# A change to a kernel

A Trainium2 kernel in Tile. Each change is traced through the code before it is run; then its result is given, and at the end why.

## The inputs

From the reference program:

~~~python
D_MODEL = 2048
BATCH = 1
SEQ = 1024
DEPTH = 1
D_MIX = D_MODEL
RWKV_W = D_MIX // 2
HGRN_W = D_MIX - RWKV_W
RWKV_HEAD = 64
RWKV_HEADS = RWKV_W // RWKV_HEAD
HGRN_EXPAND = 128
HGRN_HEADS = HGRN_W // HGRN_EXPAND
HGRN_DV = HGRN_W // HGRN_HEADS
DECAY_LORA = 96
A_LORA = 96
CHUNK = 64
NORM_EPS = 1e-6
LNX_EPS = 64e-5
N_RWKV_COLS = 4 * RWKV_W + DECAY_LORA + A_LORA
N_HGRN_COLS = 4 * HGRN_W
N_IN = N_RWKV_COLS + N_HGRN_COLS
kernel_name = "hymba_rwkv7_hgrn2_layer"
_first_inputs = setup_inputs
_narrow_inputs = setup_inputs
_drawn_inputs = setup_inputs
def setup_inputs(seed: int = 0) -> dict:
    key = jax.random.key(seed)
    ks = jax.random.split(key, 20)
    f32 = jnp.float32
    nrm = lambda k, s, sc: (jax.random.normal(k, s, f32) * sc)
    return {
        "x": nrm(ks[0], (BATCH, SEQ, D_MODEL), 1.0),
        "norm_g": 1.0 + nrm(ks[1], (DEPTH, D_MODEL), 0.02),
        "w_in": nrm(ks[2], (DEPTH, D_MODEL, N_IN), D_MODEL ** -0.5),
        "mu": jax.random.uniform(ks[3], (DEPTH, N_RWKV_COLS), f32, 0.0, 1.0),
        "w0": jax.random.uniform(ks[4], (DEPTH, RWKV_W), f32, -4.0, 0.0),
        "w2": nrm(ks[5], (DEPTH, DECAY_LORA, RWKV_W), 0.1),
        "a0": nrm(ks[6], (DEPTH, RWKV_W), 0.1),
        "a2": nrm(ks[7], (DEPTH, A_LORA, RWKV_W), 0.1),
        "k_k": 0.85 + nrm(ks[8], (DEPTH, RWKV_W), 0.02),
        "k_a": 1.0 + nrm(ks[9], (DEPTH, RWKV_W), 0.02),
        "r_k": nrm(ks[10], (DEPTH, RWKV_HEADS, RWKV_HEAD), 0.1),
        "lnx_w": 1.0 + nrm(ks[11], (DEPTH, RWKV_W), 0.02),
        "lnx_b": nrm(ks[12], (DEPTH, RWKV_W), 0.01),
        "hgrn_norm_g": 1.0 + nrm(ks[13], (DEPTH, HGRN_W), 0.02),
        "lb_param": nrm(ks[14], (DEPTH + 1, HGRN_W), 0.1),
        "w_out": nrm(ks[15], (DEPTH, D_MIX, D_MODEL), D_MIX ** -0.5),
        "final_g": 1.0 + nrm(ks[16], (D_MODEL,), 0.02),
    }
def setup_inputs(seed=0):
    import zlib
    import numpy as np
    out = dict(_first_inputs(seed))
    spreads = {}
    factors = {'a0': 4.554,
     'k_k': 8.0,
     'k_a': 8.0,
     'lnx_w': 8.0,
     'lnx_b': 8.0,
     'hgrn_norm_g': 7.459,
     'final_g': 2.899}
    for name, (base, spread) in spreads.items():
        noise = np.random.default_rng([zlib.crc32(name.encode()), seed]).standard_normal(out[name].shape)
        drawn = base * np.exp(spread * noise) if base else spread * noise
        out[name] = __import__('jax').numpy.asarray(drawn.astype(out[name].dtype))
    for name, factor in factors.items():
        out[name] = (out[name] * factor).astype(out[name].dtype)
    return out
def setup_inputs(seed=0):
    out = dict(_narrow_inputs(seed))
    wider = {'k_k': 11.39,
     'k_a': 3.76,
     'lnx_w': 5.09,
     'lnx_b': 10.34,
     'hgrn_norm_g': 4.25,
     'final_g': 3.26}
    for name, times in wider.items():
        mean = out[name].mean()
        out[name] = (mean + times * (out[name] - mean)).astype(out[name].dtype)
    return out
def setup_inputs(seed=0):
    import zlib
    import numpy as np
    out = dict(_drawn_inputs(seed))
    spreads = {}
    factors = {}
    for name, (base, spread) in spreads.items():
        noise = np.random.default_rng([zlib.crc32(name.encode()), seed]).standard_normal(out[name].shape)
        drawn = base * np.exp(spread * noise) if base else spread * noise
        out[name] = __import__('jax').numpy.asarray(drawn.astype(out[name].dtype))
    for name, factor in factors.items():
        out[name] = (out[name] * factor).astype(out[name].dtype)
    return out
~~~

## The kernel

This version passes the check below. Parts that the changes do not touch are left out, as marked.

~~~python
import math
from functools import partial
from contextlib import ExitStack
import numpy as np
import concourse.bass as bass
import concourse.tile as tile
from concourse import mybir
F32 = mybir.dt.float32
F32R = mybir.dt.float32r
U8 = mybir.dt.uint8
AF = mybir.ActivationFunctionType
ALU = mybir.AluOpType
AX = mybir.AxisListType
P = 128
T = 1024
D = 2048
W = 1024
HT = 512
NK = D // P
NP = 8
LORA = 96
KS = 8
C0 = math.exp(-0.5)
NORM_EPS = 1e-6
LNX_EPS = 64e-5
# ... lines 26 to 31 left out
CID, CBU, CPB, CPK, CBO, CO2, CRS, CIQ, NCST = 0, 128, 256, 512, 768, 896, 898, 1410, 1666
LEVELS = (1, 2, 4, 8, 16, 32)
def shape_constants():
    c = np.zeros((P, NCST), np.float32)
    p = np.arange(P)
    c[:, CID : CID + P] = np.eye(P)
    hs, ss = (p // 32) % 2, 32 * (p // 64) + p % 32
    c[:, CBU : CBU + P] = hs[:, None] == (p // 64)[None, :]
    t = np.arange(64)
    for base, s in ((CPB, ss), (CPK, p % 64)):
        le = s[:, None] <= t[None, :]
        lt = s[:, None] < t[None, :]
        c[:, base : base + 256] = np.concatenate([le, lt, lt, le], axis=1)
    c[:, CBO : CBO + P] = (p // 64)[:, None] == (p // 64)[None, :]
    c[:, CO2 : CO2 + 2] = (p // 64)[:, None] == np.arange(2)[None, :]
    c[:, CRS : CRS + HT] = (np.arange(HT) % 64 != 0)[None, :]
    q = p // 32
    iq = np.arange(8)[None, :, None] + 8 * q[:, None, None] == np.arange(32)[None, None, :]
    c[:, CIQ : CIQ + 256] = iq.reshape(P, 256)
    m = np.zeros((P, P + 64 * len(LEVELS)), np.float32)
    m[:, :P] = np.eye(P)
    u = np.arange(64)
    for l, b in enumerate(LEVELS):
        lo = 2 * b * (u // b)
        m[:, P + 64 * l : P + 64 * (l + 1)] = (p[:, None] >= lo) & (p[:, None] < lo + b)
    return c, m
class Layer:
    def __init__(self, ctx, tc):
        self.tc, self.nc = tc, tc.nc
        self.sq = self.nc.sync
        self.cp = ctx.enter_context(tc.tile_pool(name="const", bufs=1))
        self.ps = ctx.enter_context(tc.tile_pool(name="ps", bufs=1, space=bass.MemoryType.PSUM))
        self.dr = ctx.enter_context(tc.tile_pool(name="dr", bufs=1, space=bass.MemoryType.DRAM))
    def constants(self, cst, msk, vecs):
        nc, cp = self.nc, self.cp
        self.cst = cp.tile([P, CIQ], F32, name="cst")
        self.csrc = cst
        self.msk = cp.tile([P, P + 64 * len(LEVELS)], U8, name="msk")
        self.vec = cp.tile([P, NVEC], F32, name="vec")
# ... lines 71 to 73 left out
        self.ident = self.cst[:, CID : CID + P]
        self.mhalf = cp.tile([P, 8], F32, name="mhalf")
        nc.vector.memset(self.mhalf, -0.5)
        v = self.vec
        self.omu = cp.tile([P, 34], F32, name="omu")
        nc.vector.tensor_scalar(self.omu[:, 0:32], v[:, VMU : VMU + 32], -1.0, 1.0, op0=ALU.mult, op1=ALU.add)
        nc.vector.tensor_scalar(self.omu[:, 32:34], v[:, VMWD : VMWD + 2], -1.0, 1.0, op0=ALU.mult, op1=ALU.add)
        self.hw0 = cp.tile([P, NP], F32, name="hw0")
        self.ha0 = cp.tile([P, NP], F32, name="ha0")
        self.hka = cp.tile([P, NP], F32, name="hka")
        self.oka = cp.tile([P, NP], F32, name="oka")
        self.hhn = cp.tile([P, NP], F32, name="hhn")
# ... lines 86 to 89 left out
        mx = cp.tile([P, NP], F32, name="lbmx")
        e = cp.tile([P, 2, NP], F32, name="lbe")
# ... lines 92 to 97 left out
        lb = cp.tile([P, NP], F32, name="lb")
        nc.vector.tensor_tensor(lb, e[:, 0, :], mx, op=ALU.mult)
        self.fm = cp.tile([P, NP], F32, name="fm")
        self.fc = cp.tile([P, NP], F32, name="fc")
        nc.vector.tensor_scalar(self.fm, lb, -0.5, 0.5, op0=ALU.mult, op1=ALU.add)
        nc.vector.tensor_tensor(self.fc, lb, self.fm, op=ALU.add)
    def scan_state(self, ctx):
        nc = self.nc
        self.sp = ctx.enter_context(self.tc.tile_pool(name="scan", bufs=1))
        sp = self.sp
        mf = sp.tile([P, P + 64 * len(LEVELS)], F32, name="mf", tag="PB")
        nc.sync.dma_start(out=mf, in_=self.msrc)
        nc.gpsimd.tensor_copy(self.msk, mf)
        self.rstate = [self.dr.tile([P, P], F32, name=f"rstate{i}") for i in range(NP)]
        self.hstate = [self.dr.tile([P, P], F32, name=f"hstate{i}") for i in range(NP)]
        self.carry = sp.tile([P, 34], F32, name="carry")
        self.AT = sp.tile([P, 4, P], F32, name="AT")
        self.Ep = sp.tile([P, 8, 65], F32, name="Ep")
        self.Bb = sp.tile([P, 8, P], F32, name="Bb")
        self.Kb = sp.tile([P, 8, P], F32, name="Kb")
        self.Vt = sp.tile([P, 8, P], F32, name="Vt")
        self.TT = sp.tile([P, 8, P], F32, name="TT")
        self.Pb = sp.tile([64, 8, 64], F32, name="Pb")
        self.Xh = sp.tile([64, 8, 64], F32, name="Xh")
        for t in (self.AT, self.Bb, self.Kb, self.Vt, self.TT, self.Pb, self.Xh):
            nc.gpsimd.memset(t, 0.0)
        nc.gpsimd.memset(self.Ep[:, :, 0:1], 1.0)
    def psum(self, tag, bufs):
        return self.ps.tile([P, 512], F32, name=tag, tag=tag, bufs=bufs)
    def pg(self):
        return self.psum("g", 2)
    def pm(self):
        return self.psum("m", 3)
    def pc(self):
        return self.psum("c", 3)
    def tmp(self, name, bufs=1, n=HT, parts=P, tag=None):
        return self.sp.tile([parts, n], F32, name=name, tag=tag or name, bufs=bufs)
    def col_tile(self, name):
        return self.ap.tile([P, HT + 1], F32, name=name, tag="a", bufs=AB)
    def shifted(self, dst, ps, col, mu, half, rows=P):
        nc = self.nc
        s = self.col_tile("shift")
        nc.scalar.activation(s[:rows, 1:], ps[:rows, :], AF.Copy, scale=mu[:rows])
        if half == 0:
            nc.gpsimd.memset(s[:rows, 0:1], 0.0)
            nc.gpsimd.tensor_copy(self.carry[:rows, col : col + 1], s[:rows, HT : HT + 1])
        else:
            nc.gpsimd.tensor_copy(s[:rows, 0:1], self.carry[:rows, col : col + 1])
        nc.vector.scalar_tensor_tensor(
            dst, ps[:rows, :], self.omu[:rows, col : col + 1], s[:rows, 0:HT], op0=ALU.mult, op1=ALU.add
        )
    def rwkv_evac(self, which, i, half, ps):
        nc = self.nc
        mu = self.vec[:, VMU + 8 * which + i : VMU + 8 * which + i + 1]
        t = self.col_tile(("r_", "k_", "v_", "g_")[which])[:, 0:HT]
        self.shifted(t, ps, 8 * which + i, mu, half)
        if which == 3:
            th = self.tmp("th", 2)
            nc.scalar.activation(th, t, AF.Tanh, scale=0.5)
            nc.vector.scalar_tensor_tensor(t, th, 1.0, t, op0=ALU.add, op1=ALU.mult)
        return t
    def hgrn_evac(self, which, i, ps):
# ... lines 160 to 170 left out
        if which == 1:
            q = self.sp.tile([P, 4, 192], F32, name="hq", tag="hq")
# ... lines 173 to 179 left out
        nc.scalar.activation(th, ps, AF.Tanh, scale=0.5)
        g = self.tmp("hg")
        nc.vector.scalar_tensor_tensor(g, th, 1.0, ps, op0=ALU.add, op1=ALU.mult)
        return g
    def hgrn_scan(self, i, half, f, k, q, v, g, y):
        nc, ident = self.nc, self.ident
        nch = 4
        cs = [slice(c * P, (c + 1) * P) for c in range(nch)]
        pt = self.pm()
# ... lines 189 to 199 left out
        AT = self.AT
# ... lines 201 to 215 left out
        for l in range(1, 8):
# ... lines 217 to 228 left out
            nt = self.sp.tile([P, n], F32, name=f"tot{b}")
# ... lines 230 to 265 left out
        st = self.sp.tile([P, 5, P], F32, name="hst")
# ... lines 267 to 283 left out
        ss = self.tmp("hss", 1, 8)
        sq = self.tmp("th", 2)
# ... lines 286 to 293 left out
        on = self.tmp("on", tag="hv")
# ... lines 295 to 298 left out
        pt = self.pm()
# ... lines 300 to 303 left out
        self.sq.dma_start(out=y, in_=yt)
    def rwkv_scan(self, i, half, r, k, v, g, thwd, adm, w2, a2, lsc, xsc, y):
        nc, sp, ident, cst = self.nc, self.sp, self.ident, self.cst
        Ep, Bb, Kb, Vt, TT = self.Ep, self.Bb, self.Kb, self.Vt, self.TT
        col = slice(i * P, (i + 1) * P)
        one = lambda tile_, off=0: tile_[:, off + i : off + i + 1]
        ch = lambda x: x.rearrange("p (c t) -> p c t", t=64)
        wa = sp.tile([LORA, 2, P], F32, name="wa")
        self.sq.dma_start(out=wa[:, 0, :], in_=w2[:, col])
        self.sq.dma_start(out=wa[:, 1, :], in_=a2[:, col])
        S = sp.tile([P, P], F32, name="S")
        if half == 0:
            nc.gpsimd.memset(S, 0.0)
        else:
            self.sq.dma_start(out=S, in_=self.rstate[i])
        kk = self.tmp("kk")
        nc.scalar.activation(kk, k, AF.Copy, scale=one(self.vec, VKK))
        ksq = self.tmp("ksq")
# ... lines 322 to 328 left out
        nc.scalar.activation(thw, pz, AF.Tanh, scale=0.5, bias=one(self.hw0))
        nc.vector.tensor_scalar_add(thw, thw, 1.0)
        G = self.tmp("G", tag="km")
        nc.vector.tensor_tensor_scan(G, cst[:, CRS : CRS + HT], thw, initial=0.0, op0=ALU.mult, op1=ALU.add)
        nc.scalar.activation(Ep[:, :, 1:65], ch(G), AF.Exp, scale=-0.5 * C0)
        Em = self.tmp("Em")
        nc.scalar.activation(Em, G, AF.Exp, scale=0.5 * C0)
# ... lines 336 to 339 left out
        nc.scalar.activation(tha, pz, AF.Tanh, scale=0.5, bias=one(self.ha0))
        yield
        pn = self.pm()
        for c in range(8):
            nc.tensor.matmul(
                pn[0:64, 2 * c : 2 * c + 2], lhsT=ksq[:, 64 * c : 64 * c + 64], rhs=cst[:, CO2 : CO2 + 2],
                start=True, stop=True,
            )
        D2 = self.tmp("D2", 1, 8)
        for b in (0, 1):
            for h in (0, 1):
                nc.vector.tensor_scalar(
                    D2[64 * b + 32 * h : 64 * b + 32 * h + 32, :],
                    pn[32 * b : 32 * b + 32, h : 16 : 2],
                    1e-24, -2.0, op0=ALU.max, op1=ALU.mult,
                )
        nc.vector.reciprocal(D2, D2)
        yield
        AR = sp.tile([P, 4, 4, 64], F32, name="AR")
        par = lambda x: x.rearrange("p (j e t) -> p j e t", e=2, t=64)
        Ev = Ep.rearrange("p (j e) t -> p j e t", e=2)
        nc.vector.tensor_tensor(AR[:, :, 1:3, :], par(kk), Ev[:, :, :, 0:64], op=ALU.mult)
        yield
        km = self.tmp("km")
        nc.vector.tensor_scalar(km, tha, one(self.hka), one(self.oka), op0=ALU.mult, op1=ALU.add)
        nc.vector.tensor_tensor(km, km, k, op=ALU.mult)
        yield
        ab = k
        nc.vector.scalar_tensor_tensor(ab, tha, 1.0, kk, op0=ALU.add, op1=ALU.mult)
        yield
        for h in (0, 1):
            hp = slice(64 * h, 64 * h + 64)
            nc.vector.tensor_tensor(
                Bb.rearrange("p c (b h t) -> p c b h t", b=2, h=2)[hp, :, :, h, :],
                ab.rearrange("p (c b t) -> p c b t", b=2, t=32)[hp],
                Em.rearrange("p (c b t) -> p c b t", b=2, t=32)[hp],
                op=ALU.mult,
            )
            yield
        nc.vector.tensor_tensor(AR[:, :, 0:4:3, :], par(r), Ev[:, :, :, 1:65], op=ALU.mult)
        yield
        PB = sp.tile([P, 8, P], F32, name="PB")
        PBv = PB.rearrange("p (j e) t -> p j (e t)", e=2)
        for _ in range(PW):
            yield
        for q in (0, 1):
            yield
            pp = self.pm()
            for c in range(4 * q, 4 * q + 4):
                nc.tensor.matmul(
                    pp[:, (c % 4) * P : (c % 4 + 1) * P], lhsT=Bb[:, c, :],
                    rhs=AR[:, c // 2, 2 * (c % 2) : 2 * (c % 2) + 2, :], start=True, stop=True,
                )
            for c in range(4 * q, 4 * q + 4):
                nc.vector.scalar_tensor_tensor(
                    PB[:, c, :], pp[:, (c % 4) * P : (c % 4 + 1) * P], D2[:, c : c + 1],
                    cst[:, CPB + (c % 2) * P : CPB + (c % 2 + 1) * P], op0=ALU.mult, op1=ALU.mult,
                )
        yield
        q_ = self.sq
        for b in (0, 1):
            for h in (0, 1):
                rows = slice(64 * b + 32 * h, 64 * b + 32 * h + 32)
                for e in (0, 1):
                    q_.dma_start(
                        out=lsc[b, e::2, h, :, :].rearrange("j s t -> s j t"),
                        in_=PBv[rows, :, 64 + 64 * e + 32 * b : 96 + 64 * e + 32 * b],
                    )
        L = sp.tile([P, 32, 32], F32, name="L")
# ... lines 409 to 412 left out
        X = sp.tile([P, 8, 32], F32, name="X")
        self.sq.dma_start(out=X.rearrange("p j t -> p (j t)"), in_=self.csrc[:, CIQ : CIQ + 256])
        for h in (0, 1):
            hp = slice(64 * h, 64 * h + 64)
            nc.vector.tensor_tensor(Kb[hp, :, 64 * h : 64 * h + 64], ch(km)[hp], ch(Em)[hp], op=ALU.mult)
            yield
        for q in (0, 1):
# ... lines 420 to 422 left out
            for h in (0, 1):
                nc.scalar.copy(
                    Vt[64 * h : 64 * h + 64, 4 * q : 4 * q + 4, 64 * h : 64 * h + 64],
                    pt[0:64, :].rearrange("p (c h n) -> p c h n", c=4, h=2)[:, :, h, :],
                )
            yield
        PK = sp.tile([P, 8, P], F32, name="PK")
        for q in (0, 1):
            pp = self.pm()
            for c in range(4 * q, 4 * q + 4):
                nc.tensor.matmul(
                    pp[:, (c % 4) * P : (c % 4 + 1) * P], lhsT=Kb[:, c, :],
                    rhs=AR[:, c // 2, 2 * (c % 2) : 2 * (c % 2) + 2, :], start=True, stop=True,
                )
            nc.vector.tensor_tensor(
                PK[:, 4 * q : 4 * q + 4, :].rearrange("p (j e) t -> p j (e t)", e=2),
                pp.rearrange("p (j x) -> p j x", j=2),
                cst[:, CPK : CPK + 256].unsqueeze(1).broadcast_to([P, 2, 256]),
                op=ALU.mult,
            )
            yield
        rk = self.tmp("ksq")
        nc.vector.scalar_tensor_tensor(rk, km, one(self.vec, VRK), r, op0=ALU.mult, op1=ALU.mult)
        for h in (0, 1):
            for e in (0, 1):
                nc.scalar.copy(
                    self.Pb[32 * h : 32 * h + 32, e::2, 32 * h : 32 * h + 32],
                    PBv[32 * h : 32 * h + 32, :, 96 + 64 * e : 128 + 64 * e],
                )
# ... lines 452 to 459 left out
        Kt = sp.tile([P, 8, P], F32, name="Kt")
        for q in (0, 1):
            pt = self.pm()
            for c in range(4 * q, 4 * q + 4):
                nc.tensor.transpose(pt[:, (c % 4) * P : (c % 4 + 1) * P], Kb[:, c, :], ident)
            nc.scalar.copy(Kt[:, 4 * q : 4 * q + 4, :], pt.rearrange("p (c n) -> p c n", c=4))
            yield
        nc.gpsimd.memset(L.rearrange("p s t -> p (s t)")[:, 0:1024:33], 1.0)
        for t in range(1, 32):
            w = sp.tile([P, 8, 32], F32, name="Xw")
            nc.vector.tensor_tensor(
                w[:, :, 0 : t + 1], X[:, :, 0 : t + 1],
                L[:, 0 : t + 1, t].unsqueeze(1).broadcast_to([P, 8, t + 1]), op=ALU.mult,
            )
            nc.vector.tensor_reduce(X[:, :, t : t + 1], w[:, :, 0 : t + 1], axis=AX.X, op=ALU.add)
            if t % SUB == SUB - 1:
                yield
        q_.dma_start(
            out=xsc.rearrange("b c h (q s) t -> q (b c h) (s t)", q=4), in_=X.rearrange("p s t -> p (s t)")
        )
        Xl = sp.tile([64, 8, 32], F32, name="Xl", tag="X")
        q_.dma_start(out=Xl, in_=xsc[0].rearrange("c h s t -> (h s) c t"))
# ... lines 482 to 486 left out
        for b in (0, 1):
            for e in (0, 1):
                ab0 = 64 * (1 - e) + 32 * b
                for h in (0, 1):
                    q_.dma_start(
                        out=TT[ab0 : ab0 + 32, e::2, 64 * b + 32 * h : 64 * b + 32 * h + 32],
                        in_=xsc[b, e::2, h].rearrange("j s t -> s j t"),
                    )
        Bt = sp.tile([P, 8, P], F32, name="Bt", tag="L")
        for q in (0, 1):
            pt = self.pm()
            for c in range(4 * q, 4 * q + 4):
                nc.tensor.transpose(pt[:, (c % 4) * P : (c % 4 + 1) * P], Bb[:, c, :], ident)
            for c in range(4 * q, 4 * q + 4):
                nc.scalar.activation(
                    Bt[:, c, :], pt[:, (c % 4) * P : (c % 4 + 1) * P], AF.Copy, scale=D2[:, c : c + 1]
                )
            yield
            yield
        for _ in range(XWAIT):
            yield
        Xt = sp.tile([64, 8, 32], F32, name="Xt", tag="Xw")
# ... lines 509 to 516 left out
        Y1 = sp.tile([64, 8, 32], F32, name="Y1", tag="X")
# ... lines 518 to 520 left out
        p2 = self.pm()
# ... lines 522 to 525 left out
        for e in (0, 1):
            nc.scalar.copy(
                TT[64 * (1 - e) : 64 * (1 - e) + 32, e::2, 64:P],
                p2[0:32, :].rearrange("p (j e t) -> p j e t", e=2, t=64)[:, :, e, :],
# ... lines 530 to 533 left out
        Y = sp.tile([P, 4, P], F32, name="Y", tag="kk")
        for c in range(8):
            e = c % 2
            yr = slice(64 * e, 64 * e + 64)
            wc = Ep[:, c, 64:65]
            ps = self.pc()
            nc.tensor.matmul(ps[:, 0:P], lhsT=PK[:, c, :], rhs=Vt[:, c, :], start=True, stop=False)
            nc.tensor.matmul(ps[:, 0:P], lhsT=AR[:, c // 2, 2 * e : 2 * e + 2, :], rhs=S, start=False, stop=True)
            R = sp.tile([P, P], F32, name="R")
            nc.scalar.copy(R, ps[:, 0:P])
            SW = sp.tile([P, P], F32, name="SW")
            nc.scalar.activation(SW, S, AF.Copy, scale=wc)
            yield
            pu = self.pc()
            nc.tensor.matmul(pu[:, 0:P], lhsT=TT[:, c, :], rhs=R, start=True, stop=True)
            U = sp.tile([P, P], F32, name="U")
            nc.vector.tensor_tensor(U, pu[:, 0:P], cst[:, CBU : CBU + P], op=ALU.mult)
            pq = self.pc()
            nc.tensor.matmul(pq[:, 0:P], lhsT=Kt[:, c, :], rhs=Vt[:, c, :], start=True, stop=False)
            yield
            nc.tensor.matmul(pq[:, 0:P], lhsT=Bt[:, c, :], rhs=U, start=False, stop=True)
            nc.vector.scalar_tensor_tensor(S, pq[:, 0:P], wc, SW, op0=ALU.mult, op1=ALU.add)
            nc.tensor.matmul(ps[:, P : 2 * P], lhsT=PB[:, c, :], rhs=U, start=True, stop=True)
            nc.vector.tensor_tensor(Y[yr, c // 2, :], ps[yr, P : 2 * P], R[yr, :], op=ALU.add)
            yield
        if half == 0:
            self.sq.dma_start(out=self.rstate[i], in_=S)
        Yg = Y.rearrange("p j (h n) -> p (j h) n", h=2)
        st = self.sp.tile([P, 3, 8], F32, name="gn")
# ... lines 563 to 567 left out
        sq = self.tmp("th", 2)
# ... lines 569 to 582 left out
        pt = self.pm()
# ... lines 584 to 586 left out
        nc.vector.scalar_tensor_tensor(yt, pt, one(self.vec, VLW), bv, op0=ALU.mult, op1=ALU.add)
        nc.vector.scalar_tensor_tensor(yt, yt, 0.5, g, op0=ALU.mult, op1=ALU.mult)
        self.sq.dma_start(out=y, in_=yt)
    def split(self, hi, lo, src, engine=None):
        nc = self.nc
        nc.scalar.copy(hi, src)
        (engine or nc.vector).tensor_tensor(lo, src, hi.bitcast(F32), op=ALU.subtract)
    def weights(self, blocks):
        self.plan, self.part = [], 0
        self.raws, self.parts = [], []
        for w, col, n in blocks:
            ks = PART // max(n, P)
            self.plan += [(w, col, n, k, ks) for k in range(0, NK, ks)]
    def feed(self):
        nc, wp, plan = self.nc, self.wp, self.plan
        while len(self.raws) * 2 < min(self.part + DAHEAD, len(plan)):
            w, col, n, k, ks = plan[len(self.raws) * 2]
            raw = wp.tile([P, 2 * ks, PART // ks], F32, name="raw", bufs=RAWB)
# ... lines 605 to 609 left out
        while len(self.parts) < min(self.part + SAHEAD, len(plan)):
# ... lines 611 to 614 left out
            else:
                hi = wp.tile([P, ks, PART // ks], F32R, name="whi", bufs=WB)
                lo = wp.tile([P, ks, PART // ks], F32R, name="wlo", bufs=WB)
# ... lines 618 to 621 left out
        return self.parts[self.part - 1]
    def gemm(self, xs, evac, refill=None, last=False, ahead=None):
        nc = self.nc
        n = self.plan[self.part][2]
        ps = self.pg()
        for kk in range(NK):
# ... lines 628 to 645 left out
    def tile_product(self, ps, x, a, hi, lo, first, last):
        mm, ts = self.nc.tensor.matmul, slice(a * P, (a + 1) * P)
        mm(ps, lhsT=x[:, 0, ts], rhs=hi, start=first, stop=False)
        mm(ps, lhsT=x[:, 0, ts], rhs=lo, start=False, stop=False)
        mm(ps, lhsT=x[:, 1, ts], rhs=hi, start=False, stop=last)
    def out_gemm(self, xs, half, refill=None, last=False):
        _, col, n, _, ks = self.plan[self.part]
        self.odd = not self.odd
        ps = [t()[:, 0:n] for t in ((self.pg, self.pg, self.pc, self.pc) if self.odd else (self.pm, self.pm, self.pm, self.pc))]
        for kk in range(NK):
# ... lines 656 to 668 left out
        _, col, n, _, ks = self.plan[self.part]
# ... lines 670 to 682 left out
    def step(self):
        for lane in list(self.scans):
            todo = self.scans[lane]
            if next(todo[0], self) is self:
                todo.pop(0)
                if not todo:
                    del self.scans[lane]
    def queue(self, lane, scan):
        where = self.held if self.hold and lane == "out" else self.scans
        where.setdefault(lane, []).append(scan)
    def drain(self, lane):
        for scan in self.scans.pop(lane, []):
            for _ in scan:
                pass
    def release(self):
        for lane, todo in self.held.items():
            self.scans.setdefault(lane, []).extend(todo)
        self.held = {}
    def flush(self):
        if self.evac:
            self.evac()
        self.evac = None
    def rstd(self, ss, n, count):
        nc = self.nc
        nc.gpsimd.tensor_scalar(ss, ss, 1.0 / count, NORM_EPS, op0=ALU.mult, op1=ALU.add)
        nc.gpsimd.tensor_tensor(ss, ss, self.mhalf[:, 0:n], op=ALU.pow)
    def prep(self, xp, x, ng, half, xs):
        nc = self.nc
        xv = x[half * HT : (half + 1) * HT, :].rearrange("(a p) d -> p a d", p=P)
        ss = self.cp.tile([P, 4, 2], F32, name="xss")
        rs = self.cp.tile([P, 4], F32, name="xrs")
        xr = xp.tile([P, 4, D], F32, name="xr")
        sq = xp.tile([P, 2, D // 2], F32, name="sq")
# ... lines 716 to 733 left out
        for k in range(NK):
            pt = self.pm()
            xs.append(self.xp.tile([P, 2, HT], F32R, name="xs", tag="xs", bufs=NK))
# ... lines 737 to 744 left out
    def prep_ahead(self, x, ng, half, dst):
        nc = self.nc
        xv = x[half * HT : (half + 1) * HT, :].rearrange("(a p) d -> p a d", p=P)
        ss = self.cp.tile([P, 4, 4], F32, name="xsa")
# ... lines 749 to 756 left out
        rs = self.cp.tile([P, 4], F32, name="xra")
# ... lines 758 to 774 left out
    def refill(self, src, xs):
        nc, wp = self.nc, self.wp
        got = []
        for k in range(-YL, NK):
            while len(got) < min(k // 2 + YB, NK // 2):
                t = wp.tile([P, 2, HT], F32, name="raw", bufs=RAWB)
# ... lines 781 to 783 left out
            if k >= 0:
                x = self.xp.tile([P, 2, HT], F32R, name="xs", tag="xs", bufs=NK)
# ... lines 786 to 788 left out
    def out_evac(self, j, ps):
        ot = self.col_tile("ot")[:, 0:HT]
        self.nc.scalar.copy(ot, ps)
        self.queue("out", self.out_rows(j, ot))
# ... lines 793 to 797 left out
        pt = self.pm()
# ... lines 799 to 809 left out
    def out_square(self, half, a, col, n):
        nc, (h, ss) = self.nc, self.hs[half]
        sq = self.op.tile([P, HT], F32, name="sq", bufs=2)
        j = self.nss[half][a]
        self.nss[half][a] += 1
        nc.scalar.activation(sq[:, 0:n], h[a][:, col : col + n], AF.Square, accum_out=ss[:, a, j : j + 1])
    def out_gain(self, half, a, col, n):
        hc = self.hs[half][0][a][:, col : col + n]
        self.nc.vector.tensor_tensor(hc, hc, self.fg[:, col : col + n], op=ALU.mult)
    def out_add(self, half, a, col, ps):
        hc = self.hs[half][0][a][:, col : col + ps.shape[-1]]
        self.nc.vector.tensor_tensor(hc, hc, ps, op=ALU.add)
    def out_cols(self, half, col, ps):
        n = ps[0].shape[-1]
        for a in range(4):
            self.out_add(half, a, col, ps[a])
            yield
        for a in range(4):
            self.out_square(half, a, col, n)
            yield
        for a in range(4):
            self.out_gain(half, a, col, n)
            yield
    def out_load(self, x, half):
        nc, op = self.nc, self.op
        h = [op.tile([P, D], F32, name="h", bufs=4) for _ in range(4)]
        self.hs.append((h, op.tile([P, 4, 8], F32, name="oss", bufs=2)))
        for a in range(4):
            row = half * HT + a * P
            (nc.gpsimd if half else nc.sync).dma_start(out=h[a], in_=x[row : row + P, :])
            yield
    def out_store(self, out, half, a, last):
        nc, (h, ss) = self.nc, self.hs[half]
        rs = self.op.tile([P, 1], F32, name="hrs", bufs=4)
# ... lines 844 to 848 left out
        row = half * HT + a * P
# ... lines 850 to 860 left out
    def out_finish(self, out, half):
        for a in range(4):
            yield from self.out_store(out, half, a, D)
OWAIT = 16
PART = 512
LAST = 256
LASTK = PART // LAST
RAWB = 5
WB = 4
KH = 4
DAHEAD = 8
SAHEAD = 3
EVAC = 0
SUB = 1
XWAIT = 8
HW0 = 8
PREP = 3
HLOAD = 10
PW = 3
OW = 3
LW = 12
HW1 = 3
AB = 7
YB = 3
YL = 8
OPEN = 4
AHEAD = 2
def layer_kernel(tc, x, w_in, w2, a2, w_out, final_g, ng, vecs, cst, msk, out):
    nc = tc.nc
    with ExitStack() as ctx:
        ctx.enter_context(tc.manual_schedule())
        L = Layer(ctx, tc)
        L.xp = ctx.enter_context(tc.tile_pool(name="xs", bufs=1))
        L.wp = ctx.enter_context(tc.tile_pool(name="w", bufs=1))
        L.scans, L.held, L.hold, L.evac, L.hs = {}, {}, False, None, []
        L.nss = [4 * [0], 4 * [0]]
        ngt = L.cp.tile([P, NK], F32, name="ngt")
        nc.sync.dma_start(out=ngt, in_=ng)
        L.constants(cst, msk, vecs)
        ysc = [[L.dr.tile([P, HT], F32, name=f"y{h}_{j}") for j in range(NK)] for h in (0, 1)]
        xsc = [L.dr.tile([P, HT], F32, name=f"x1_{k}") for k in range(NK)]
# ... lines 902 to 912 left out
        L.ap = ctx.enter_context(tc.tile_pool(name="cols", bufs=1))
        xs = []
        with tc.tile_pool(name="x", bufs=1) as xp:
# ... lines 916 to 921 left out
        with ExitStack() as sctx:
            L.scan_state(sctx)
            for half in (0, 1):
                nxt = []
                lora = {}
                def wd(ps):
                    lora["w"] = L.tmp("thwd", 1, HT, LORA)
                    L.shifted(lora["w"], ps, 32, L.vec[:, VMWD : VMWD + 1], half, LORA)
                    nc.scalar.activation(lora["w"], lora["w"], AF.Tanh)
                def ad(ps):
                    lora["a"] = L.tmp("adm", 1, HT, LORA)
                    L.shifted(lora["a"], ps, 33, L.vec[:, VMAD : VMAD + 1], half, LORA)
                def rwkv(ps, which, i, half, got):
                    got[which] = L.rwkv_evac(which, i, half, ps)
                    if which == 3:
                        lsc = L.dr.tile([2, 8, 2, 32, 32], F32, name="lsc", bufs=2)
                        inv = L.dr.tile([2, 8, 2, 32, 32], F32, name="inv", bufs=2)
                        args = (got[0], got[1], got[2], got[3], lora["w"], lora["a"], w2, a2, lsc, inv)
                        L.queue("rwkv", L.rwkv_scan(i, half, *args, ysc[half][i]))
                def hgrn(ps, which, i, half, got):
                    got[which] = L.hgrn_evac(which, i, ps)
                    if which == 3:
                        args = (*got[0], got[1], got[2], got[3])
                        L.queue("hgrn", L.hgrn_scan(i, half, *args, ysc[half][NP + i]))
# ... lines 946 to 975 left out
        L.op = ctx.enter_context(tc.tile_pool(name="op", bufs=1))
        L.fg = L.op.tile([P, D], F32, name="fg")
        L.kept = [L.op.tile([P, NK, LAST], F32R, name=n) for n in ("khi", "klo")]
# ... lines 979 to 982 left out
        L.odd = False
# ... lines 984 to 994 left out
def pack(blocks):
    cols = []
    for b in blocks:
        b = np.asarray(b).reshape(-1)
        if b.size == LORA:
            b = np.concatenate([b, np.zeros(P - LORA, b.dtype)])
        cols.append(b.reshape(-1, P).T)
    return np.ascontiguousarray(np.concatenate(cols, axis=1))
def kernel(x, norm_g, w_in, mu, w0, w2, a0, a2, k_k, k_a, r_k, lnx_w, lnx_b, hgrn_norm_g, lb_param, w_out, final_g):
# ... lines 1004 to 1009 left out
    cst, msk = shape_constants()
# ... lines 1011 to 1024 left out
    aps = [nc.dram_tensor(f"in_{n}", a.shape, mybir.dt.from_np(a.dtype), kind="ExternalInput").ap() for n, a in ins.items()]
    aps.append(nc.dram_tensor("out", (T, D), F32, kind="ExternalOutput").ap())
# ... lines 1027 to 1031 left out
~~~

## The check

Each version is built for the chip and then run in the instruction-level simulator with its race detector on. The run must end, and the outputs must be finite and agree with the reference within bounds. A version can fail by a data race, a semaphore race, a deadlock, NaN or inf, wrong values, a read of memory that it has not written, or a refusal by the build. The simulator fills memory that was never written with NaN and refuses most reads of bytes that still belong to an earlier tile. Tile gives a tile its slot at its first write; tiles of one tag take their slots in the order in which the code first writes them, while other ready work may be reordered; a deadlock over slots is found when the kernel is built.

## Change 1, to the kernel above

~~~diff
--- before.py
+++ after.py
@@ -29,21 +29,17 @@
 VMU, VW0, VA0, VKK, VKA, VRK, VLW, VLB, VHN, VLP, VMWD, VMAD, NVEC = (
     0, 32, 40, 48, 56, 64, 72, 80, 88, 96, 112, 113, 114,
 )
-CID, CBU, CPB, CPK, CBO, CO2, CRS, CIQ, NCST = 0, 128, 256, 512, 768, 896, 898, 1410, 1666
+CID, CPK, CBO, CRS, CIQ, NCST = 0, 128, 384, 512, 1024, 1280
 LEVELS = (1, 2, 4, 8, 16, 32)
 def shape_constants():
     c = np.zeros((P, NCST), np.float32)
     p = np.arange(P)
     c[:, CID : CID + P] = np.eye(P)
-    hs, ss = (p // 32) % 2, 32 * (p // 64) + p % 32
-    c[:, CBU : CBU + P] = hs[:, None] == (p // 64)[None, :]
     t = np.arange(64)
-    for base, s in ((CPB, ss), (CPK, p % 64)):
-        le = s[:, None] <= t[None, :]
-        lt = s[:, None] < t[None, :]
-        c[:, base : base + 256] = np.concatenate([le, lt, lt, le], axis=1)
+    le = (p % 64)[:, None] <= t[None, :]
+    lt = (p % 64)[:, None] < t[None, :]
+    c[:, CPK : CPK + 256] = np.concatenate([le, lt, lt, le], axis=1)
     c[:, CBO : CBO + P] = (p // 64)[:, None] == (p // 64)[None, :]
-    c[:, CO2 : CO2 + 2] = (p // 64)[:, None] == np.arange(2)[None, :]
     c[:, CRS : CRS + HT] = (np.arange(HT) % 64 != 0)[None, :]
     q = p // 32
     iq = np.arange(8)[None, :, None] + 8 * q[:, None, None] == np.arange(32)[None, None, :]
@@ -105,21 +101,18 @@
         nc = self.nc
         self.sp = ctx.enter_context(self.tc.tile_pool(name="scan", bufs=1))
         sp = self.sp
-        mf = sp.tile([P, P + 64 * len(LEVELS)], F32, name="mf", tag="PB")
+        mf = sp.tile([P, P + 64 * len(LEVELS)], F32, name="mf", tag="BK")
         nc.sync.dma_start(out=mf, in_=self.msrc)
         nc.gpsimd.tensor_copy(self.msk, mf)
-        self.rstate = [self.dr.tile([P, P], F32, name=f"rstate{i}") for i in range(NP)]
+        self.rstate = [self.dr.tile([P, 64], F32, name=f"rstate{i}") for i in range(NP)]
         self.hstate = [self.dr.tile([P, P], F32, name=f"hstate{i}") for i in range(NP)]
         self.carry = sp.tile([P, 34], F32, name="carry")
         self.AT = sp.tile([P, 4, P], F32, name="AT")
         self.Ep = sp.tile([P, 8, 65], F32, name="Ep")
-        self.Bb = sp.tile([P, 8, P], F32, name="Bb")
-        self.Kb = sp.tile([P, 8, P], F32, name="Kb")
-        self.Vt = sp.tile([P, 8, P], F32, name="Vt")
-        self.TT = sp.tile([P, 8, P], F32, name="TT")
+        self.TT = sp.tile([P, 4, P], F32, name="TT")
         self.Pb = sp.tile([64, 8, 64], F32, name="Pb")
         self.Xh = sp.tile([64, 8, 64], F32, name="Xh")
-        for t in (self.AT, self.Bb, self.Kb, self.Vt, self.TT, self.Pb, self.Xh):
+        for t in (self.AT, self.TT, self.Pb, self.Xh):
             nc.gpsimd.memset(t, 0.0)
         nc.gpsimd.memset(self.Ep[:, :, 0:1], 1.0)
     def psum(self, tag, bufs):
@@ -304,18 +297,21 @@
         self.sq.dma_start(out=y, in_=yt)
     def rwkv_scan(self, i, half, r, k, v, g, thwd, adm, w2, a2, lsc, xsc, y):
         nc, sp, ident, cst = self.nc, self.sp, self.ident, self.cst
-        Ep, Bb, Kb, Vt, TT = self.Ep, self.Bb, self.Kb, self.Vt, self.TT
+        Ep, TT, q_ = self.Ep, self.TT, self.sq
         col = slice(i * P, (i + 1) * P)
         one = lambda tile_, off=0: tile_[:, off + i : off + i + 1]
         ch = lambda x: x.rearrange("p (c t) -> p c t", t=64)
+        par = lambda x: x.rearrange("p (j e t) -> p j e t", e=2, t=64)
+        hp = (slice(0, 64), slice(64, P))
         wa = sp.tile([LORA, 2, P], F32, name="wa")
-        self.sq.dma_start(out=wa[:, 0, :], in_=w2[:, col])
-        self.sq.dma_start(out=wa[:, 1, :], in_=a2[:, col])
-        S = sp.tile([P, P], F32, name="S")
-        if half == 0:
-            nc.gpsimd.memset(S, 0.0)
-        else:
-            self.sq.dma_start(out=S, in_=self.rstate[i])
+        q_.dma_start(out=wa[:, 0, :], in_=w2[:, col])
+        q_.dma_start(out=wa[:, 1, :], in_=a2[:, col])
+        X = sp.tile([P, 9, P], F32, name="Xs")
+        for h in (0, 1):
+            if half == 0:
+                nc.gpsimd.memset(X[hp[h], 0, hp[h]], 0.0)
+            else:
+                q_.dma_start(out=X[hp[h], 0, hp[h]], in_=self.rstate[i][hp[h], :])
         kk = self.tmp("kk")
         nc.scalar.activation(kk, k, AF.Copy, scale=one(self.vec, VKK))
         ksq = self.tmp("ksq")
@@ -340,26 +336,19 @@
         nc.scalar.activation(tha, pz, AF.Tanh, scale=0.5, bias=one(self.ha0))
         yield
         pn = self.pm()
-        for c in range(8):
-            nc.tensor.matmul(
-                pn[0:64, 2 * c : 2 * c + 2], lhsT=ksq[:, 64 * c : 64 * c + 64], rhs=cst[:, CO2 : CO2 + 2],
-                start=True, stop=True,
-            )
-        D2 = self.tmp("D2", 1, 8)
-        for b in (0, 1):
-            for h in (0, 1):
-                nc.vector.tensor_scalar(
-                    D2[64 * b + 32 * h : 64 * b + 32 * h + 32, :],
-                    pn[32 * b : 32 * b + 32, h : 16 : 2],
-                    1e-24, -2.0, op0=ALU.max, op1=ALU.mult,
-                )
-        nc.vector.reciprocal(D2, D2)
-        yield
-        AR = sp.tile([P, 4, 4, 64], F32, name="AR")
-        par = lambda x: x.rearrange("p (j e t) -> p j e t", e=2, t=64)
+        nc.tensor.matmul(pn, lhsT=cst[:, CBO : CBO + P], rhs=ksq, start=True, stop=True)
+        kn = self.tmp("kn", tag="ksq")
+        nc.vector.tensor_scalar(kn, pn, 1e-24, -2.0, op0=ALU.max, op1=ALU.mult)
+        nc.vector.reciprocal(kn, kn)
+        nc.gpsimd.tensor_tensor(kn, kn, kk, op=ALU.mult)
+        yield
+        LH = sp.tile([P, 2, 8, P], F32, name="LH")
+        LHv = LH.rearrange("p h (j e) (x t) -> p h j (e x) t", e=2, x=2)
         Ev = Ep.rearrange("p (j e) t -> p j e t", e=2)
-        nc.vector.tensor_tensor(AR[:, :, 1:3, :], par(kk), Ev[:, :, :, 0:64], op=ALU.mult)
-        yield
+        for h in (0, 1):
+            nc.gpsimd.tensor_tensor(
+                LHv[hp[h], h, :, 0:4:3, :], par(r)[hp[h]], Ev[hp[h], :, :, 1:65], op=ALU.mult
+            )
         km = self.tmp("km")
         nc.vector.tensor_scalar(km, tha, one(self.hka), one(self.oka), op0=ALU.mult, op1=ALU.add)
         nc.vector.tensor_tensor(km, km, k, op=ALU.mult)
@@ -367,88 +356,72 @@
         ab = k
         nc.vector.scalar_tensor_tensor(ab, tha, 1.0, kk, op0=ALU.add, op1=ALU.mult)
         yield
+        BK = sp.tile([P, 8, P], F32, name="BK")
+        for x, flip in ((ab, 0), (km, 1)):
+            for h in (0, 1):
+                nc.vector.tensor_tensor(BK[hp[h], :, hp[h ^ flip]], ch(x)[hp[h]], ch(Em)[hp[h]], op=ALU.mult)
+                yield
         for h in (0, 1):
-            hp = slice(64 * h, 64 * h + 64)
             nc.vector.tensor_tensor(
-                Bb.rearrange("p c (b h t) -> p c b h t", b=2, h=2)[hp, :, :, h, :],
-                ab.rearrange("p (c b t) -> p c b t", b=2, t=32)[hp],
-                Em.rearrange("p (c b t) -> p c b t", b=2, t=32)[hp],
-                op=ALU.mult,
-            )
-            yield
-        nc.vector.tensor_tensor(AR[:, :, 0:4:3, :], par(r), Ev[:, :, :, 1:65], op=ALU.mult)
-        yield
-        PB = sp.tile([P, 8, P], F32, name="PB")
-        PBv = PB.rearrange("p (j e) t -> p j (e t)", e=2)
+                LHv[hp[h], h, :, 1:3, :], par(kn)[hp[h]], Ev[hp[h], :, :, 0:64], op=ALU.mult
+            )
+            yield
+        PA = sp.tile([P, 8, 64], F32, name="PA")
+        PR = sp.tile([P, 8, 64], F32, name="PR")
         for _ in range(PW):
             yield
-        for q in (0, 1):
-            yield
-            pp = self.pm()
-            for c in range(4 * q, 4 * q + 4):
-                nc.tensor.matmul(
-                    pp[:, (c % 4) * P : (c % 4 + 1) * P], lhsT=Bb[:, c, :],
-                    rhs=AR[:, c // 2, 2 * (c % 2) : 2 * (c % 2) + 2, :], start=True, stop=True,
+        for h in (0, 1):
+            for q in (0, 1):
+                pp = self.pm()
+                cs = slice(4 * q, 4 * q + 4)
+                for c in range(4 * q, 4 * q + 4):
+                    nc.tensor.matmul(
+                        pp[:, (c % 4) * P : (c % 4 + 1) * P], lhsT=BK[hp[h], c, :], rhs=LH[hp[h], h, c, :],
+                        start=True, stop=True,
+                    )
+                pv = pp.rearrange("p (j x) -> p j x", j=2)
+                nc.scalar.copy(PA[hp[h], cs, :].rearrange("p (j e) t -> p j (e t)", e=2), pv[hp[h], :, 64:192])
+                nc.vector.tensor_tensor(
+                    LH[hp[1 - h], h, cs, :].rearrange("p (j e) t -> p j (e t)", e=2),
+                    pv[hp[1 - h]],
+                    cst[hp[1 - h], CPK : CPK + 256].unsqueeze(1).broadcast_to([64, 2, 256]),
+                    op=ALU.mult,
                 )
-            for c in range(4 * q, 4 * q + 4):
-                nc.vector.scalar_tensor_tensor(
-                    PB[:, c, :], pp[:, (c % 4) * P : (c % 4 + 1) * P], D2[:, c : c + 1],
-                    cst[:, CPB + (c % 2) * P : CPB + (c % 2 + 1) * P], op0=ALU.mult, op1=ALU.mult,
+                nc.vector.tensor_tensor(
+                    PR[hp[h], cs, :].rearrange("p (j e) t -> p j e t", e=2),
+                    pv.rearrange("p j (x t) -> p j x t", t=64)[hp[h], :, 0:4:3, :],
+                    cst[hp[h], CPK : CPK + 64].unsqueeze(1).unsqueeze(1).broadcast_to([64, 2, 2, 64]),
+                    op=ALU.mult,
                 )
-        yield
-        q_ = self.sq
+                yield
+                yield
         for b in (0, 1):
             for h in (0, 1):
-                rows = slice(64 * b + 32 * h, 64 * b + 32 * h + 32)
-                for e in (0, 1):
-                    q_.dma_start(
-                        out=lsc[b, e::2, h, :, :].rearrange("j s t -> s j t"),
-                        in_=PBv[rows, :, 64 + 64 * e + 32 * b : 96 + 64 * e + 32 * b],
-                    )
+                q_.dma_start(
+                    out=lsc[b, :, h].rearrange("c s t -> s c t"),
+                    in_=PA[64 * h + 32 * b : 64 * h + 32 * b + 32, :, 32 * b : 32 * b + 32],
+                )
         L = sp.tile([P, 32, 32], F32, name="L")
         q_.dma_start(
             out=L.rearrange("p s t -> p (s t)"),
             in_=lsc.rearrange("b c h s t -> (b c h) (s t)").unsqueeze(0).broadcast_to([4, 32, 1024]),
         )
-        X = sp.tile([P, 8, 32], F32, name="X")
-        self.sq.dma_start(out=X.rearrange("p j t -> p (j t)"), in_=self.csrc[:, CIQ : CIQ + 256])
-        for h in (0, 1):
-            hp = slice(64 * h, 64 * h + 64)
-            nc.vector.tensor_tensor(Kb[hp, :, 64 * h : 64 * h + 64], ch(km)[hp], ch(Em)[hp], op=ALU.mult)
-            yield
+        Xi = sp.tile([P, 8, 32], F32, name="X")
+        q_.dma_start(out=Xi.rearrange("p j t -> p (j t)"), in_=self.csrc[:, CIQ : CIQ + 256])
         for q in (0, 1):
             pt = self.pm()
             for c in range(4 * q, 4 * q + 4):
                 nc.tensor.transpose(pt[0:64, (c % 4) * P : (c % 4 + 1) * P], v[:, 64 * c : 64 * c + 64], ident)
             for h in (0, 1):
                 nc.scalar.copy(
-                    Vt[64 * h : 64 * h + 64, 4 * q : 4 * q + 4, 64 * h : 64 * h + 64],
+                    X[hp[1 - h], 4 * q : 4 * q + 4, hp[h]],
                     pt[0:64, :].rearrange("p (c h n) -> p c h n", c=4, h=2)[:, :, h, :],
                 )
-            yield
-        PK = sp.tile([P, 8, P], F32, name="PK")
-        for q in (0, 1):
-            pp = self.pm()
-            for c in range(4 * q, 4 * q + 4):
-                nc.tensor.matmul(
-                    pp[:, (c % 4) * P : (c % 4 + 1) * P], lhsT=Kb[:, c, :],
-                    rhs=AR[:, c // 2, 2 * (c % 2) : 2 * (c % 2) + 2, :], start=True, stop=True,
-                )
-            nc.vector.tensor_tensor(
-                PK[:, 4 * q : 4 * q + 4, :].rearrange("p (j e) t -> p j (e t)", e=2),
-                pp.rearrange("p (j x) -> p j x", j=2),
-                cst[:, CPK : CPK + 256].unsqueeze(1).broadcast_to([P, 2, 256]),
-                op=ALU.mult,
-            )
             yield
         rk = self.tmp("ksq")
         nc.vector.scalar_tensor_tensor(rk, km, one(self.vec, VRK), r, op0=ALU.mult, op1=ALU.mult)
         for h in (0, 1):
-            for e in (0, 1):
-                nc.scalar.copy(
-                    self.Pb[32 * h : 32 * h + 32, e::2, 32 * h : 32 * h + 32],
-                    PBv[32 * h : 32 * h + 32, :, 96 + 64 * e : 128 + 64 * e],
-                )
+            nc.scalar.copy(self.Pb[32 * h : 32 * h + 32, :, 32 * h : 32 * h + 32], PA[64 * h : 64 * h + 32, :, 32:64])
         yield
         yield
         pb = self.pm()
@@ -457,25 +430,25 @@
         nc.vector.tensor_tensor(bv, pb, v, op=ALU.mult)
         nc.scalar.activation(bv, bv, AF.Identity, bias=one(self.vec, VLB))
         yield
-        Kt = sp.tile([P, 8, P], F32, name="Kt")
+        BKt = sp.tile([P, 8, P], F32, name="BKt")
         for q in (0, 1):
             pt = self.pm()
             for c in range(4 * q, 4 * q + 4):
-                nc.tensor.transpose(pt[:, (c % 4) * P : (c % 4 + 1) * P], Kb[:, c, :], ident)
-            nc.scalar.copy(Kt[:, 4 * q : 4 * q + 4, :], pt.rearrange("p (c n) -> p c n", c=4))
+                nc.tensor.transpose(pt[:, (c % 4) * P : (c % 4 + 1) * P], BK[:, c, :], ident)
+            nc.scalar.copy(BKt[:, 4 * q : 4 * q + 4, :], pt.rearrange("p (c n) -> p c n", c=4))
             yield
         nc.gpsimd.memset(L.rearrange("p s t -> p (s t)")[:, 0:1024:33], 1.0)
         for t in range(1, 32):
             w = sp.tile([P, 8, 32], F32, name="Xw")
             nc.vector.tensor_tensor(
-                w[:, :, 0 : t + 1], X[:, :, 0 : t + 1],
+                w[:, :, 0 : t + 1], Xi[:, :, 0 : t + 1],
                 L[:, 0 : t + 1, t].unsqueeze(1).broadcast_to([P, 8, t + 1]), op=ALU.mult,
             )
-            nc.vector.tensor_reduce(X[:, :, t : t + 1], w[:, :, 0 : t + 1], axis=AX.X, op=ALU.add)
+            nc.vector.tensor_reduce(Xi[:, :, t : t + 1], w[:, :, 0 : t + 1], axis=AX.X, op=ALU.add)
             if t % SUB == SUB - 1:
                 yield
         q_.dma_start(
-            out=xsc.rearrange("b c h (q s) t -> q (b c h) (s t)", q=4), in_=X.rearrange("p s t -> p (s t)")
+            out=xsc.rearrange("b c h (q s) t -> q (b c h) (s t)", q=4), in_=Xi.rearrange("p s t -> p (s t)")
         )
         Xl = sp.tile([64, 8, 32], F32, name="Xl", tag="X")
         q_.dma_start(out=Xl, in_=xsc[0].rearrange("c h s t -> (h s) c t"))
@@ -489,20 +462,9 @@
                 ab0 = 64 * (1 - e) + 32 * b
                 for h in (0, 1):
                     q_.dma_start(
-                        out=TT[ab0 : ab0 + 32, e::2, 64 * b + 32 * h : 64 * b + 32 * h + 32],
+                        out=TT[ab0 : ab0 + 32, :, 64 * h + 32 * b : 64 * h + 32 * b + 32],
                         in_=xsc[b, e::2, h].rearrange("j s t -> s j t"),
                     )
-        Bt = sp.tile([P, 8, P], F32, name="Bt", tag="L")
-        for q in (0, 1):
-            pt = self.pm()
-            for c in range(4 * q, 4 * q + 4):
-                nc.tensor.transpose(pt[:, (c % 4) * P : (c % 4 + 1) * P], Bb[:, c, :], ident)
-            for c in range(4 * q, 4 * q + 4):
-                nc.scalar.activation(
-                    Bt[:, c, :], pt[:, (c % 4) * P : (c % 4 + 1) * P], AF.Copy, scale=D2[:, c : c + 1]
-                )
-            yield
-            yield
         for _ in range(XWAIT):
             yield
         Xt = sp.tile([64, 8, 32], F32, name="Xt", tag="Xw")
@@ -525,39 +487,51 @@
             )
         for e in (0, 1):
             nc.scalar.copy(
-                TT[64 * (1 - e) : 64 * (1 - e) + 32, e::2, 64:P],
-                p2[0:32, :].rearrange("p (j e t) -> p j e t", e=2, t=64)[:, :, e, :],
+                TT[64 * (1 - e) : 64 * (1 - e) + 32].rearrange("p j (h b t) -> p j h b t", h=2, b=2)[:, :, :, 1, :],
+                p2[0:32, :].rearrange("p (j e h t) -> p j e h t", e=2, h=2, t=32)[:, :, e],
             )
         yield
         yield
         yield
         Y = sp.tile([P, 4, P], F32, name="Y", tag="kk")
         for c in range(8):
-            e = c % 2
-            yr = slice(64 * e, 64 * e + 64)
+            j, e = c // 2, c % 2
+            yr, ar = hp[e], hp[1 - e]
             wc = Ep[:, c, 64:65]
             ps = self.pc()
-            nc.tensor.matmul(ps[:, 0:P], lhsT=PK[:, c, :], rhs=Vt[:, c, :], start=True, stop=False)
-            nc.tensor.matmul(ps[:, 0:P], lhsT=AR[:, c // 2, 2 * e : 2 * e + 2, :], rhs=S, start=False, stop=True)
+            for h in (0, 1):
+                for x in (0, 1):
+                    nc.tensor.matmul(ps[hp[x], hp[h]], lhsT=LH[:, h, c, hp[x]], rhs=X[:, c, hp[h]], start=True, stop=True)
             R = sp.tile([P, P], F32, name="R")
             nc.scalar.copy(R, ps[:, 0:P])
-            SW = sp.tile([P, P], F32, name="SW")
-            nc.scalar.activation(SW, S, AF.Copy, scale=wc)
+            SW = sp.tile([P, 64], F32, name="SW")
+            for h in (0, 1):
+                nc.gpsimd.tensor_scalar_mul(SW[hp[h], :], X[hp[h], c, hp[h]], wc[hp[h]])
             yield
             pu = self.pc()
-            nc.tensor.matmul(pu[:, 0:P], lhsT=TT[:, c, :], rhs=R, start=True, stop=True)
-            U = sp.tile([P, P], F32, name="U")
-            nc.vector.tensor_tensor(U, pu[:, 0:P], cst[:, CBU : CBU + P], op=ALU.mult)
-            pq = self.pc()
-            nc.tensor.matmul(pq[:, 0:P], lhsT=Kt[:, c, :], rhs=Vt[:, c, :], start=True, stop=False)
-            yield
-            nc.tensor.matmul(pq[:, 0:P], lhsT=Bt[:, c, :], rhs=U, start=False, stop=True)
-            nc.vector.scalar_tensor_tensor(S, pq[:, 0:P], wc, SW, op0=ALU.mult, op1=ALU.add)
-            nc.tensor.matmul(ps[:, P : 2 * P], lhsT=PB[:, c, :], rhs=U, start=True, stop=True)
-            nc.vector.tensor_tensor(Y[yr, c // 2, :], ps[yr, P : 2 * P], R[yr, :], op=ALU.add)
+            for h in (0, 1):
+                nc.tensor.matmul(pu[hp[h], 0:64], lhsT=TT[ar, j, hp[h]], rhs=R[ar, hp[h]], start=True, stop=True)
+            nc.vector.tensor_copy(X[hp[0], c, hp[0]], pu[hp[0], 0:64])
+            nc.scalar.copy(X[hp[1], c, hp[1]], pu[hp[1], 0:64])
+            yield
+            if c < 7 or half == 0:
+                pq = self.pc()
+                for h in (0, 1):
+                    nc.tensor.matmul(pq[hp[h], 0:64], lhsT=BKt[:, c, hp[h]], rhs=X[:, c, hp[h]], start=True, stop=True)
+                for h in (0, 1):
+                    nc.vector.scalar_tensor_tensor(
+                        X[hp[h], c + 1, hp[h]], pq[hp[h], 0:64], wc[hp[h]], SW[hp[h], :], op0=ALU.mult, op1=ALU.add
+                    )
+            for h in (0, 1):
+                nc.tensor.matmul(
+                    ps[yr, P + 64 * h : P + 64 * h + 64], lhsT=PR[hp[h], c, :], rhs=X[hp[h], c, hp[h]],
+                    start=True, stop=True,
+                )
+            nc.vector.tensor_tensor(Y[yr, j, :], ps[yr, P : 2 * P], R[yr, :], op=ALU.add)
             yield
         if half == 0:
-            self.sq.dma_start(out=self.rstate[i], in_=S)
+            for h in (0, 1):
+                q_.dma_start(out=self.rstate[i][hp[h], :], in_=X[hp[h], 8, hp[h]])
         Yg = Y.rearrange("p j (h n) -> p (j h) n", h=2)
         st = self.sp.tile([P, 3, 8], F32, name="gn")
         nc.vector.tensor_reduce(st[:, 0, :].unsqueeze(2), Yg, axis=AX.X, op=ALU.add)
~~~

### Trace

1. Hunks in order.
- Constants: CBU, CPB, CO2 go; CID 0, CPK 128..384, CBO 384..512, CRS 512..1024, CIQ 1024..1280.
- scan_state: `mf` moves to tag "BK"; `rstate` is [P,64]; Bb, Kb, Vt go; TT is [P,4,P].
- rwkv_scan head: `X` ("Xs", [P,9,P]) replaces S; diagonal blocks of slot 0 are set or loaded.
- Norm: one matmul into `pn` [128,512]; `kn` on tag "ksq"; LH [P,2,8,P] replaces AR.
- BK [P,8,P] holds ab and km; PA, PR are new; products go into `pm` tiles with K=64.
- lsc from PA; `Xi` keeps tag "X"; V goes to the off-diagonal blocks of X; PK goes; Pb from PA; BKt.
- TT DMA and p2 copy get a new layout; Bt (tag "L") goes.
- Chunk loop: new matmuls into `ps`, `pu`, `pq` (tag "c", 3 bufs); the state store reads X slot 8.

2. Constants. `cst` is [P, CIQ] = 1024 columns and CRS+HT = 1024, so it fits. NCST = 1024+256 = 1280. The load of `cst` lies in lines left out.

3. Tag "ksq", one slot. Can it deadlock? `ksq` is last read by the `pn` matmul; `kn` is first written from `pn` after that. `kn` is read by the LHv[...,1:3,:] products, which are written in the code before `rk` takes the slot. No cycle forms. Tag "BK": `mf` is [P,512], BK is 1024 floats, the slot takes the larger; `mf` is released after the copy to `msk`. Tag "km": G is read by the two Exp calls before `km` is written. SBUF shrinks: Bb, Kb, Vt, PB, PK, AR, S and half of TT and SW go (about 27 KiB); Xs 4.5, LH 8, BK 4, PA 2, PR 2 come (20.5 KiB); BKt equals Kt.

4. Who writes X before the reads? `rhs=X[:, c, hp[h]]` reads all 128 partitions. For h=0, c=0: rows 0:64, columns 0:64 come from the memset or the DMA; rows 64:128, columns 0:64 come from `X[hp[1 - h], 4q:4q+4, hp[h]]`. For c=3 the diagonal is written by trip 2 as `X[hp[h], c + 1, hp[h]]`. For c=7 it is written by trip 6. Slot 8 is written when `half == 0` and read only then, diagonal blocks alone. All bytes are covered.

5. LH, BK, PA, PR. LHv index (e x): 0 and 3 take r, 1 and 2 take kn, on rows hp[h]. Rows hp[1-h] of LH[:, h] are written from `pv[hp[1 - h]]` for q=0,1, so chunks 0..7 are full. BK[hp[h], :, hp[h]] is ab·Em, BK[hp[h], :, hp[1-h]] is km·Em. So output rows hp[h] of `pp` are the b products and rows hp[1-h] the k products, which match the PA/PR and LH copies. Columns 64:192 of `pv` are blocks 1,2, the kn blocks for e=0,1. The CPK mask [le, lt, lt, le] matches r, kn, kn, r. Two SBUF inputs start on the same partition in each Vector op: par(kn)[hp[h]] with Ev[hp[h]]. The GpSimd ops touch SBUF only. Each `pp` tile is used by one h, so one row tile per bank.

6. Scale. The factor -1/(2|kk|²) moves from index s (D2 on PB and Bt) to kn at index t. With A = Ks + PK V and U_old = D·U scaling, U_t = A_t + Σ D_s P[s,t] U_s; W = D U gives W_t = D_t A_t + D_t Σ P[s,t] W_s. The new form computes W, and Bt and PB without D act on W. The algebra agrees.

7. Inverse. PA is unmasked. The loop reads `L[:, 0 : t + 1, t]`, rows s ≤ t, and the diagonal is set to 1.0, so entries below the diagonal are not read; Pb takes rows 0:32, columns 32:64, all s < t. TT rows ab0 = 64(1-e)+32b, columns 64h+32b; the p2 copy fills b=1 columns on rows of s-block 0; the block (rows b=1, columns b=0) stays 0 from the memset. For e=0, kn rows of `ps` are x=1, rows 64:128 = `ar`. Consistent. Lines that form Xh, Xt, Y1 and p2 are left out.

8. c=0: ps, pu, pq take three slots of tag "c". c=1: the first pu is released after its two copies, which frees a slot for ps. c=7, half 1: two tiles only. No cycle within the lane. The four matmuls `ps[hp[x], hp[h]]` have K=128, each start=True, stop=True; start clears bits, not data, and nothing accumulates. `pu`: both h use rows `ar`, one row tile, two column tiles. `pq`: K=128, two column tiles. The read-then-overwrite of X diagonal (SW read on GpSimd, then U) is a dependency Tile tracks.

9. Copies out of `pu`. Vector reads partitions 0:64, Scalar reads 64:128 of one bank. These are different quadrants, which the Trainium skill, "PSUM — Partial Sum Buffer", measures as clean. Tile also serializes pairs of two engines on one bank.

10. The Y matmuls. Do they share a bank across row tiles? c=0: e=0, yr=0:64.
- h=0: out `ps[0:64, 128:192]`, lhsT `PR[0:64, 0, :]`, rhs `X[0:64, 0, 0:64]`: row tile at 0.
- h=1: out `ps[0:64, 192:256]`, lhsT `PR[64:128, 0, :]`, rhs `X[64:128, 0, 64:128]`: row tile at 64.
The Trainium skill, "TensorE: Matmul & The Clock Gate", says the row position follows the operands' start partition and that matmuls in distinct row groups run concurrently. Both outputs lie in the one 2 KiB bank of `ps`, bytes 512..1024, quadrants 0 and 1. They are adjacent on TensorE, with no `yield` and no data dependency between them, since the columns are disjoint. Tile gives two TensorE instructions queue order only, which does not cover writes from different row tiles of one tiling mode into one bank × quadrant. The PSUM page states that two row tiles of one tiling mode writing one bank × quadrant raise the collision at four or more columns; here there are 64. Any waits of h=0 come before it; h=1 waits on the Scalar copy of U, which the earlier `pq` matmul (K=128) already awaited at c=0. Nothing holds h=1 back: the pair collides.

11. Tail. The store of `X[hp[h], 8, hp[h]]` to `rstate` [P,64] matches the load in half 1, and Tile orders the DRAM tile.

12. Weighing. Steps 2 to 9 and 11 close. Step 10 stands: two row tiles write one bank and the same quadrants, unordered, on every chunk. It is first met at c=0 of the first RWKV scan, before any output exists. The forecast is a PSUM bank conflict, a data race; a refusal at build for the same pair, or a detector that lets it pass, is less likely.

Verdict before the run: it fails with a data race (chance of passing: 22 in 100).

### Result

The version failed with a data race.

~~~text
PsumBankConflict: PSUM bank conflict (core 0): PE WRITE(c_1471) and the earlier PE WRITE(c_1471) both use PSUM bank 5, partitions 0-31, and nothing orders them: the earlier instruction is PE instruction #668 and engine PE is only synchronized with PE instructions through #662. PSUM collision: two Tensor Engine matmuls from different row tiles (stationary operands at SBUF partitions 0 and 64, tiling mode 64x64) write the same PSUM bank quadrant (partitions 0-63 and 0-63) without ordering. The PE array runs different row tiles of one tiling mode concurrently; on trn2 this is NRT error 1004 (PSUM_COLLISION) at 4 or more fp32 columns per matmul and silently wrong sums at 1-2 columns.
Prior Instruction I-1512 :  PE Matmult out=[dt.float32@c_1471_set+128:[[512, 64], [1, 64]]] in=[dt.float32@Xs_842_set:[[1152, 64], [1, 64]], dt.float32@PR_942_set:[[512, 64], [1, 64]]] start_tensor_calc=True stop_tensor_calc=True tile_size=(64, 64) tile_position=(0, 0) 
Current Instruction I-1513 :  PE Matmult out=[dt.float32@c_1471_set+192:[[512, 64], [1, 64]]] in=[dt.float32@Xs_842_set+73792:[[1152, 64], [1, 64]], dt.float32@PR_942_set+32768:[[512, 64], [1, 64]]] start_tensor_calc=True stop_tensor_calc=True tile_size=(64, 64) tile_position=(64, 0)  update:S[PE_49]+=2
~~~

## Why change 1 failed

Another version passed the same check. Against the failing version:

~~~diff
--- before.py
+++ after.py
@@ -522,12 +522,11 @@
                     nc.vector.scalar_tensor_tensor(
                         X[hp[h], c + 1, hp[h]], pq[hp[h], 0:64], wc[hp[h]], SW[hp[h], :], op0=ALU.mult, op1=ALU.add
                     )
-            for h in (0, 1):
+            for h, py in ((0, ps), (1, pu)):
                 nc.tensor.matmul(
-                    ps[yr, P + 64 * h : P + 64 * h + 64], lhsT=PR[hp[h], c, :], rhs=X[hp[h], c, hp[h]],
-                    start=True, stop=True,
+                    py[yr, P : P + 64], lhsT=PR[hp[h], c, :], rhs=X[hp[h], c, hp[h]], start=True, stop=True
                 )
-            nc.vector.tensor_tensor(Y[yr, j, :], ps[yr, P : 2 * P], R[yr, :], op=ALU.add)
+                nc.vector.tensor_tensor(Y[yr, j, hp[h]], py[yr, P : P + 64], R[yr, hp[h]], op=ALU.add)
             yield
         if half == 0:
             for h in (0, 1):
~~~

The two matmuls of the last `for h in (0, 1):` in the chunk loop write `ps[yr, P + 64 * h : P + 64 * h + 64]` from `lhsT=PR[hp[h], c, :]` and `rhs=X[hp[h], c, hp[h]]`. For e=0, h=0 takes its operands at partition 0 and writes columns 128:192. h=1 takes them at partition 64 and writes columns 192:256. Both land on partitions 0-63 of one bank. These are I-1512 (`+128`, tile_position (0, 0)) and I-1513 (`+192`, tile_position (64, 0)) on `c_1471`, bank 5.

The rule is in the message: different row tiles of one tiling mode run concurrently and may not write one bank quadrant unordered. Tile gives two TensorE instructions queue order only, so it puts no wait between them; PE was synchronized only through #662 and the earlier write is #668. The passing kernel had one matmul here, with `lhsT=PB[:, c, :]` over all 128 partitions.

The repair, `for h, py in ((0, ps), (1, pu)):`, sends h=1 to `pu[yr, P : P + 64]`, another live tile and so another bank, and splits the `Y` add by head. This cures the fault. A chip would be harmed: the Trainium skill, "PSUM — Partial Sum Buffer", reports error 1004 for such a pair at four or more fp32 columns, and each matmul here writes 64.

The trace in hindsight. The forecast was right. Step 10 decided it: the pair, columns 128:192 and 192:256, row tiles 0 and 64 and partitions 0-63 all match the message. The sums of step 3 recount to 26.75 KiB removed for the tiles it lists (27.25 KiB with `U`, which it omits) and 20.5 KiB added. The result settles the two doubts of step 12: the build accepted the pair and the detector caught it. The passing version keeps the lines of steps 2 to 9 and 11 unchanged; apart from the release of `pu` in step 8, since h=1 now writes `pu` again and the `Y` add reads it, they hold in the check. Step 2 left the load of `cst` to left-out lines, and step 7 the forming of Xh, Xt, Y1 and p2. The repeats at c=1 and c=7 were not run.

To carry over. When a change splits one 128-row matmul into matmuls whose operands start at different partitions, check whether neighbouring ones write the same PSUM tile on the same quadrants; disjoint columns do not separate them, and different row tiles of one tiling mode then need separate banks, a wait or an explicit drain.
